# A change to a kernel

A Trainium2 kernel in Tile. Each change is traced through the code before it is run; then its result is given, and at the end why.

## The inputs

From the reference program:

~~~python
D_MODEL = 1024
BATCH = 1
SEQ = 512
DEPTH = 2
MIX_WIDTH = D_MODEL // 2
N_BRANCH = 3
NORM_EPS = 1e-6
SGU_GROUPS = 4
SGU_CHUNK = 128
SGU_WIDTH = MIX_WIDTH
SGU_GROUP_DIM = SGU_WIDTH // SGU_GROUPS
SWA_HEADS = 8
SWA_KV_HEADS = 2
SWA_HEAD_DIM = MIX_WIDTH // SWA_HEADS
SWA_GROUP = SWA_HEADS // SWA_KV_HEADS
WINDOW = 128
ROPE_THETA = 500000.0
ROPE_DIM = SWA_HEAD_DIM // 4
DN_HEADS = 4
DN_HEAD_DIM = MIX_WIDTH // DN_HEADS
DN_CONV = 4
DN_CHUNK = 64
D_FF = ((8 * D_MODEL // 3 + 255) // 256) * 256
IN_WIDTHS = (SGU_WIDTH, SGU_WIDTH,
             SWA_HEADS * SWA_HEAD_DIM, SWA_KV_HEADS * SWA_HEAD_DIM, SWA_KV_HEADS * SWA_HEAD_DIM,
             3 * MIX_WIDTH, MIX_WIDTH, DN_HEADS, DN_HEADS,
             N_BRANCH * D_MODEL)
IN_COLS = sum(IN_WIDTHS)
kernel_name = 'hybrid_gated_parallel_mixers'
_first_inputs = setup_inputs
~~~

The reference program's inputs, by name, type and shape:

~~~text
x: float32 [1, 512, 1024]
positions: int32 [1, 512]
attn_norm: float32 [2, 1024]
w_in: float32 [2, 1024, 6920]
sgu_ln_g: float32 [2, 512]
sgu_ln_b: float32 [2, 512]
sgu_w: float32 [2, 4, 128, 128]
sgu_b: float32 [2, 4, 128]
attn_sinks: float32 [2, 8]
dn_conv_w: float32 [2, 4, 1536]
dn_a_log: float32 [2, 4]
dn_dt_bias: float32 [2, 4]
dn_norm: float32 [2, 128]
w_branch: float32 [2, 3, 512, 1024]
w_out: float32 [2, 1024, 1024]
ffn_norm: float32 [2, 1024]
w_gate_up: float32 [2, 1024, 5632]
w_down: float32 [2, 2816, 1024]
final_norm: float32 [1024]
~~~

## The kernel

This version passes the check below. Parts that the changes do not touch are left out, as marked.

~~~python
import math
from contextlib import ExitStack, nullcontext
import numpy as np
import concourse.bass as bass
import concourse.tile as tile
from concourse import mybir
from concourse._compat import with_exitstack
F32 = mybir.dt.float32
F32R = mybir.dt.float32r
I32 = mybir.dt.int32
AF = mybir.ActivationFunctionType
ALU = mybir.AluOpType
PE = mybir.EngineType.PE
AX = mybir.AxisListType
P = 128
T = 512
NCH = T // P
D = 1024
KT = D // P
DEPTH = 2
FF = 2816
KF = FF // P
EPS = 1e-6
HEAD_PERM = [0, 4, 1, 5, 2, 6, 3, 7]
LEVELS = [16, 32]
CI_QKV, CI_U, CI_Q, CI_V, CI_Z, CI_G = 0, 12, 16, 20, 24, 28
N_CI = 52
PAGES = {"kv": 2, "aq": 4, "fm": 12, "zg": 4, "gv": 4, "ax": 8, "la": 8, "kd": 4, "gt": 4}
BANKS = {"pa": 2, "pd": 2}
N_ROT = 5
PRIO = 6000
def f32_bits(v, bits):
    m, e = math.frexp(v)
    return math.ldexp(round(m * (1 << bits)), e - bits)
class Issue:
    def __init__(self):
        self.now = 0.0
        self.events = {}
        self.streams = []
    def spawn(self, rank, gen, delay=0.0):
        self.streams.append([rank, len(self.streams), gen, self.now + delay, None])
        self.streams.sort(key=lambda s: s[:2])
    def set(self, name, delay=0.0):
        self.events[name] = self.now + delay
    def run(self):
# ... lines 46 to 71 left out
def hybrid_kernel(ctx, tc, x0, pos, wi, wkv, wb, wo, wg, wd, gn, convw, lngb, sguw, sgub,
                  sinks, alog, dtb, dnn, out, depth=DEPTH, dbg=None):
    nc = tc.nc
    PSUM = bass.MemoryType.PSUM
    dbg = dbg or {}
    const = ctx.enter_context(tc.tile_pool(name="const", bufs=1))
    lay = ctx.enter_context(tc.tile_pool(name="lay", bufs=1))
    base = ctx.enter_context(tc.tile_pool(name="base", bufs=1))
    wst = ctx.enter_context(tc.tile_pool(name="wst", bufs=3))
    psum = ctx.enter_context(tc.tile_pool(name="psum", bufs=4, space=PSUM))
    dram = ctx.enter_context(tc.tile_pool(name="dram", bufs=1, space=bass.MemoryType.DRAM))
    uid = [0]
    def nm(s):
        uid[0] += 1
        return f"{s}_{uid[0]}"
    pools = {}
    def pg(tag, name, shape=(P, T), dt=F32):
        return pools["mix"].tile(list(shape), dt, tag=tag, name=nm(name), bufs=PAGES[tag])
    def rot(name):
        return base.tile([P, T], F32, tag="rot", name=nm(name), bufs=N_ROT)
    def mm_bank():
        return psum.tile([P, 512], F32, tag="mm", name=nm("mm"))
    def bank(tag):
        return psum.tile([P, 512], F32, tag=tag, name=nm(tag), bufs=BANKS[tag])
    def cst(shape, name, dt=F32):
        return const.tile(shape, dt, name=name, tag=name)
    def wload(src, n=1024, ahead=True):
        st = wst.tile([P, 1024], F32, tag="st", name=nm("st"), bufs=2)
        hi = wst.tile([P, 1024], F32R, tag="wh", name=nm("wh"))
        lo = wst.tile([P, 1024], F32R, tag="wl", name=nm("wl"))
        with tc.high_priority() if ahead else nullcontext():
            nc.sync.dma_start(st[:, :n], src)
            nc.scalar.copy(hi[:, :n], st[:, :n])
            nc.vector.tensor_tensor(lo[:, :n], st[:, :n], hi[:, :n].bitcast(F32), ALU.subtract)
        return hi, lo
    xp = tc.tile_pool(name="x0", bufs=1, reuse_waits="tile")
# ... lines 108 to 111 left out
    for k in range(KT):
        if k % 2 == 0 and k < 6:
            kv0.append(wload(wkv[0, k // 2], 528, False))
        xt = x0p.tile([P, T], F32, name=f"x0_{k}")
# ... lines 116 to 118 left out
    ones = cst([P, P], "ones")
    nc.gpsimd.memset(ones, 1.0)
    def tri(name, pattern, base_, cm, cmp):
        t = cst([P, P], name)
        nc.gpsimd.affine_select(t, ones, pattern=pattern, compare_op=cmp, fill=0.0, base=base_,
                                channel_multiplier=cm)
        return t
    ident = tri("ident", [[1, P]], 0, -1, ALU.is_equal)
    tri_le = tri("tri_le", [[1, P]], 0, -1, ALU.is_ge)
    tri_gt = tri("tri_gt", [[-1, P]], 0, 1, ALU.is_gt)
    blk = {}
    tmp = tc.tile_pool(name="tmpc", bufs=1, reuse_waits="tile")
    tmpc = tmp.__enter__()
    for b in (16, 32, 64):
        t = cst([P, P], f"blk{b}") if b == 16 else tmpc.tile([P, P], F32, name=f"blk{b}")
# ... lines 134 to 146 left out
    amask = cst([P, 2, P], "amask")
    zer = tmpc.tile([P, P], F32, name="zer")
# ... lines 149 to 160 left out
    def rope_tables():
        with tc.tile_pool(name="rope", bufs=1) as rp:
            pi32 = rp.tile([P, NCH], I32, name="pi32")
            nc.sync.dma_start(pi32, pos)
            pf = rp.tile([P, NCH], F32, name="pf")
            nc.vector.tensor_copy(pf, pi32)
            inv = rp.tile([P, NCH, 8], F32, name="inv")
            for j in range(8):
                nc.vector.memset(inv[:, :, j:j + 1], float(np.float32(500000.0) ** np.float32(-(2 * j) / 16.0)))
            ang = rp.tile([P, NCH, 8], F32, name="ang")
            nc.vector.tensor_tensor(ang, inv, pf.unsqueeze(2).broadcast_to([P, NCH, 8]), ALU.mult)
            magic = 12582912.0
            n = rp.tile([P, NCH, 8], F32, name="n")
            nh = rp.tile([P, NCH, 8], F32, name="nh")
# ... lines 175 to 188 left out
            w = rp.tile([P, NCH, 8], F32, name="w")
# ... lines 190 to 194 left out
    MM = 0.215
    def fm_acc(ps, w, off, xs, first, last):
        wh, wl = w
        for i, (xh, xl) in enumerate(xs):
            sl = slice(off + i * P, off + (i + 1) * P)
            nc.tensor.matmul(ps, lhsT=wh[:, sl], rhs=xh, start=first and i == 0, stop=False)
            nc.tensor.matmul(ps, lhsT=wh[:, sl], rhs=xl, start=False, stop=False)
            nc.tensor.matmul(ps, lhsT=wl[:, sl], rhs=xh, start=False, stop=last and i == len(xs) - 1)
            yield 3 * MM, 0.0
    def fm_tile(src, xs):
        ps = mm_bank()
        yield from fm_acc(ps, wload(src), 0, xs, True, True)
        return ps
# ... lines 208 to 222 left out
    def split_hl(k):
        return (base.tile([P, T], F32R, tag=f"hH{k}", name=nm("hH")),
                base.tile([P, T], F32R, tag=f"hL{k}", name=nm("hL")))
    class Norm:
        def __init__(self, gi, final=False, split=KT - 1):
            self.gi = gi
            self.final = final
            self.split = split
            self.accs = []
            self.xs = []
# ... lines 233 to 248 left out
            if self.final:
                nc.gpsimd.tensor_scalar(xt, xt, g, 1.0, ALU.mult, ALU.mult)
        def finish(self):
            ps = bank("pa")
            for c in range(NCH):
                nc.tensor.matmul(ps[:, c:c + 1], lhsT=self.accs[0][:, c * P:(c + 1) * P], rhs=ones[:, 0:1],
                                 start=True, stop=True)
            ms = base.tile([P, NCH], F32, tag="ms", name=nm("ms"), bufs=2)
            nc.vector.tensor_scalar(ms, ps[:, :NCH], 1.0 / D, EPS, ALU.mult, ALU.add)
            self.rst = base.tile([P, NCH], F32, tag="rst", name=nm("rst"), bufs=2)
            nc.gpsimd.tensor_tensor(self.rst, ms, nhalf[:, :NCH], ALU.pow)
            dg = rot("dg")
            nc.vector.tensor_tensor(dg.rearrange("p (c t) -> p c t", c=NCH),
                                    ident.unsqueeze(1).broadcast_to([P, NCH, P]),
                                    self.rst.unsqueeze(2).broadcast_to([P, NCH, P]), ALU.mult)
            yield 4 * MM, 3.0
            pr = bank("pa")
            nc.tensor.matmul(pr, lhsT=ones, rhs=dg, start=True, stop=True)
            self.rep = base.tile([P, T], F32, tag="rep", name=nm("rep"))
            nc.scalar.copy(self.rep, pr)
            issue.set(f"rep{self.gi}")
            yield 4 * MM, 0.0
    xscr = dram.tile([KT, P, T], F32, name="xscr")
    def dump(name, ap):
        if name in dbg:
            nc.sync.dma_start(dbg[name], ap)
    def layer(l, norm, first=None):
        issue.spawn(0, norm.finish(), 0.0 if first else 4.0)
        xs = norm.xs
        mix = tc.tile_pool(name=f"mix{l}", bufs=1, reuse_waits="tile")
        pools["mix"] = mix.__enter__()
        def lp(shape, name, src, pool=lay):
            t = pool.tile(shape, F32, tag=name, name=nm(name))
            nc.sync.dma_start(t, src)
            return t
# ... lines 284 to 289 left out
        nsnk = lay.tile([P, 8], F32, tag="nsnk", name=nm("nsnk"))
        nc.vector.tensor_scalar(nsnk, snk, -1.0, None, ALU.mult)
        def br_tiles(th, tl):
            return ([pg(th, "brH", dt=F32R) for i in range(4)], [pg(tl, "brL", dt=F32R) for i in range(4)])
        kraw = pg("kv", "kraw", [P, NCH, P])
        ba = lay.tile([P, NCH, 8], F32, tag="ba", name=nm("ba"))
# ... lines 296 to 299 left out
        rst8 = lay.tile([P, NCH], F32, tag="rst8", name=nm("rst8"))
        nc.vector.tensor_scalar(rst8, rst, 0.125, None, ALU.mult)
        rsth = lay.tile([P, NCH], F32, tag="rsth", name=nm("rsth"))
# ... lines 303 to 308 left out
        def small(name, n=16, bufs=1):
            return lay.tile([P, n], F32, tag=name, name=nm(name), bufs=bufs)
        def v44(t):
            return t.rearrange("p (c h) -> p c h", h=4)
        bet = small("bet")
# ... lines 314 to 334 left out
        nc.vector.scalar_tensor_tensor(spl, spl, 2.0, sx, ALU.mult, ALU.add)
        ea = small("ea", 4)
        nc.scalar.activation(ea, al, AF.Exp)
        nc.vector.tensor_scalar(ea, ea, -1.0, None, ALU.mult)
        gg = small("gg")
        nc.vector.tensor_tensor(v44(gg), v44(spl), ea.unsqueeze(1).broadcast_to([P, NCH, 4]), ALU.mult)
        pgs = bank("pa")
        for i, lt in enumerate((tri_le, tri_gt, ones)):
            nc.tensor.matmul(pgs[:, 16 * i:16 * i + 16], lhsT=lt, rhs=gg, start=True, stop=True)
        ex = small("ex", 48)
        nc.scalar.activation(ex, pgs[:, :48], AF.Exp)
        egc, ekd, ecd = ex[:, 0:16], ex[:, 16:32], ex[:, 32:48]
        negc = small("negc")
        nc.vector.tensor_scalar(negc, egc, -1.0, None, ALU.mult)
        dump("gg", gg)
        dump("ex", ex)
        dump("bet", bet)
        def dn_conv(which, h, name):
            ti = which * 4 + h
            dst = pg("fm", name)
            ps = yield from fm_tile(wi[l, CI_QKV + ti], xs)
            pre = rot("pre")
            nc.vector.tensor_tensor(pre, ps, rep, ALU.mult)
            cv = rot("cv")
            nc.scalar.activation(cv, pre, AF.Copy, scale=cw[:, ti, 3:4])
            for i in (2, 1, 0):
                n = 3 - i
                nc.vector.scalar_tensor_tensor(cv[:, n:], pre[:, :T - n], cw[:, ti, i:i + 1], cv[:, n:],
                                               ALU.mult, ALU.add)
            nc.scalar.activation(pre, cv, AF.Tanh, scale=0.5)
            nc.vector.scalar_tensor_tensor(dst, pre, 1.0, cv, ALU.add, ALU.mult)
            return dst
        def h2(t):
            return t.rearrange("p (h i) -> p h i", h=2)
        def bc(m):
            return m.unsqueeze(1).broadcast_to([P, 2, P])
        halves = []
        def hb():
            if halves:
                return halves.pop()
            t = bank("pd")
            halves.append(t[:, 256:512])
            return t[:, 0:256]
        def hs(hl):
            return slice(hl * P, (hl + 1) * P)
        blkscr = dram.tile([16, 16 * 1032], F32, name=nm("blkscr"), tag="blkscr")
        class Delta:
            def __init__(self, gi, wk):
                self.gi, self.wk = gi, wk
                self.kd = [pg("kd", "kd") for _ in range(2)]
                self.k, self.q, self.v = [], [], []
                self.la, self.ssq, self.sj, self.nk = [], {}, {}, {}
                self.S = [None]
                self.U = {}
            def wt(self, shape, name, bufs=1):
                return self.wk.tile(shape, F32, tag=name, name=nm(name), bufs=bufs)
            def col(self, c):
                return 4 * c + 2 * self.gi
            def decay(self):
                for c in range(NCH):
                    col = self.col(c)
                    lg = self.wt([P, 2, P], "Tm", 2)
                    for hl in range(2):
                        nc.gpsimd.tensor_scalar(lg[:, hl, :], tri_gt, gg[:, col + hl:col + hl + 1], 1.0,
                                                ALU.mult, ALU.mult)
                    yield 0.0, 1.2
                    la = pg("la", "la", [P, 2, 2, P])
                    ps = hb()
                    for hl in range(2):
                        nc.tensor.matmul(ps[:, hs(hl)], lhsT=lg[:, hl, :], rhs=tri_le, start=True, stop=True)
                    nc.scalar.activation(la[:, :, 1, :], h2(ps), AF.Exp)
                    nc.gpsimd.tensor_tensor(la[:, :, 1, :], la[:, :, 1, :], bc(tri_le), ALU.mult)
                    self.la.append(la)
                    yield 2 * MM, 1.0
            def keys(self):
                wt = self.wt
                for hl in range(2):
                    yield f"k{l}{2 * self.gi + hl}"
                for c in range(NCH):
                    tk = slice(c * P, (c + 1) * P)
                    col = self.col(c)
                    la = self.la[c]
                    pt, pgm = hb(), hb()
                    for hl in range(2):
                        nc.tensor.transpose(pt[:, hs(hl)], self.k[hl][:, tk], ident)
                    for hl in range(2):
                        nc.tensor.matmul(pgm[:, hs(hl)], lhsT=self.k[hl][:, tk], rhs=self.k[hl][:, tk],
                                         start=True, stop=True)
                    ss = wt([P, 2], "ss", 2)
                    jk = wt([P, P], "ojk", 1)
                    for hl in range(2):
                        nc.scalar.activation(jk, pt[:, hs(hl)], AF.Square, accum_out=ss[:, hl:hl + 1])
                    nc.vector.tensor_scalar(ss, ss, 4 * EPS, None, ALU.add)
                    nk = wt([P, 2], "nk", 8)
                    nc.gpsimd.tensor_tensor(nk, ss, half[:, :2], ALU.pow)
                    sj = wt([P, 2], "sj", 8)
                    nc.vector.reciprocal(sj, ss)
                    nc.vector.tensor_tensor(sj, sj, bet[:, col:col + 2], ALU.mult)
                    kds = wt([P, 2], "kds", 2)
                    nc.vector.tensor_tensor(kds, sj, ekd[:, col:col + 2], ALU.mult)
                    self.sj[c], self.nk[c] = sj, nk
                    for hl in range(2):
                        nc.vector.scalar_tensor_tensor(la[:, hl, 0, :], pgm[:, hs(hl)], sj[:, hl:hl + 1],
                                                       la[:, hl, 1, :], ALU.mult, ALU.mult)
                    m = 8 * self.gi + 2 * c
                    nc.gpsimd.dma_start(blkscr[m:m + 2, :P * P].rearrange("h (j i) -> j h i", i=P), la[:, :, 0, :])
                    for hl in range(2):
                        nc.vector.tensor_scalar(self.kd[hl][:, tk], pt[:, hs(hl)], kds[:, hl:hl + 1], None, ALU.mult)
                    yield 3 * MM, 1.2
            def queries(self):
# ... lines 445 to 447 left out
                for c in range(NCH):
                    tk = slice(c * P, (c + 1) * P)
                    la = self.la[c]
                    pq, pgm = hb(), hb()
                    for hl in range(2):
                        nc.tensor.transpose(pq[:, hs(hl)], self.q[hl][:, tk], ident)
                    for hl in range(2):
                        nc.tensor.matmul(pgm[:, hs(hl)], lhsT=self.k[hl][:, tk], rhs=self.q[hl][:, tk],
                                         start=True, stop=True)
                    ss = wt([P, 2], "ssq", 8)
                    jk = wt([P, P], "ojk", 1)
# ... lines 459 to 466 left out
            def values(self):
                for hl in range(2):
                    yield f"v{l}{2 * self.gi + hl}"
                for c in range(NCH):
                    tk = slice(c * P, (c + 1) * P)
                    pt = hb()
                    for hl in range(2):
                        nc.tensor.transpose(pt[:, hs(hl)], self.v[hl][:, tk], ident)
                    for hl in range(2):
                        nc.scalar.activation(self.v[hl][:, tk], pt[:, hs(hl)], AF.Copy,
                                             scale=self.nk[c][:, hl:hl + 1])
                    yield MM, 1.0
            def solve(self, c):
# ... lines 480 to 488 left out
                for b in LEVELS:
                    py = hb()
                    for hl in range(2):
                        nc.tensor.matmul(py[:, hs(hl)], lhsT=la[:, hl, 0, :], rhs=Tm[:, hl, :], start=True, stop=True)
                    ys = wt([P, 2, P], "ys", 2)
                    nc.vector.tensor_tensor(ys, h2(py), bc(lmt[b]), ALU.mult)
                    yield 2 * MM, 0.9
                    pz = hb()
                    if b == 16:
                        for hl in range(2):
                            nc.tensor.matmul(pz[:, hs(hl)], lhsT=U[:, hl, :], rhs=ys[:, hl, :], start=True, stop=True)
                        nc.vector.tensor_tensor(Tm, Tm, h2(pz), ALU.subtract)
                        U = wt([P, 2, P], "U", 6)
                        for hl in range(2):
                            nc.vector.transpose(U[:, hl, :], Tm[:, hl, :])
                    else:
                        pw = hb()
                        for hl in range(2):
                            nc.tensor.matmul(pw[0:64, hl * 64:(hl + 1) * 64], lhsT=U[0:64, hl, 0:64],
                                             rhs=ys[0:64, hl, 0:64], start=True, stop=True)
                            nc.tensor.matmul(pz[:, hs(hl)], lhsT=ys[:, hl, :], rhs=U[:, hl, :], start=True, stop=True)
                        nc.vector.tensor_tensor(Tm[0:64, :, 0:64], Tm[0:64, :, 0:64],
                                                pw[0:64, 0:128].rearrange("p (h i) -> p h i", h=2), ALU.subtract)
# ... lines 512 to 529 left out
            def solves(self):
                for c in range(NCH):
                    if c >= 3:
                        yield f"o{l}{self.gi}{c - 3}"
                    yield f"blocks{l}"
                    yield from self.solve(c)
            def scan(self):
                for hl in range(2):
                    yield f"z{l}"
                for c in range(NCH):
# ... lines 540 to 559 left out
                    if c < NCH - 1:
# ... lines 561 to 567 left out
                        else:
                            for hl in range(2):
                                nc.vector.scalar_tensor_tensor(Sn[:, hl, :], S[:, hl, :],
                                                               ecd[:, col + hl:col + hl + 1],
                                                               pS[:, hs(hl)], ALU.mult, ALU.add)
                        self.S.append(Sn)
                    o_ = U
                    if c > 0:
                        pq = hb()
                        for hl in range(2):
                            nc.tensor.matmul(pq[:, hs(hl)], lhsT=self.q[hl][:, tk], rhs=S[:, hl, :],
                                             start=True, stop=True)
                        nc.vector.tensor_tensor(o_, h2(pq), egc[:, col:col + 2].unsqueeze(2).broadcast_to([P, 2, P]),
                                                ALU.mult)
                    pa = hb()
                    for hl in range(2):
                        nc.tensor.matmul(pa[:, hs(hl)], lhsT=la[:, hl, 1, :], rhs=y[:, hl, :], start=True, stop=True)
                    if c > 0:
                        nc.vector.tensor_tensor(o_, h2(pa), o_, ALU.add)
                    else:
                        nc.scalar.copy(o_, h2(pa))
                    ms = wt([P, 2], "oms", 2)
                    jk = wt([P, P], "ojk", 1)
# ... lines 591 to 601 left out
        def blocks(wk):
            def wt(shape, name):
                return wk.tile(shape, F32, tag=name, name=nm(name))
            nx = wt([P, 16, 16], "nx")
            nc.gpsimd.dma_start(nx, blkscr.rearrange("m (n r) -> m n r", r=2064)[:, :, 0:2048]
                                .rearrange("m n (j x) -> (m n) j x", x=P)[:, :, 0:16])
            nc.vector.tensor_scalar(nx, nx, -1.0, None, ALU.mult)
            tb = wt([P, 16, 16], "tb")
            nc.gpsimd.memset(tb, 0.0)
            nc.gpsimd.memset(tb.rearrange("p a b -> p (a b)")[:, 0:256:17], 1.0)
            prd = wt([P, 240], "prd")
            for i in range(1, 16):
                v = prd[:, :i * i].rearrange("p (c k) -> p c k", k=i)
                nc.vector.tensor_tensor(v, tb[:, 0:i, 0:i].rearrange("p k c -> p c k"),
                                        nx[:, 0:i, i].unsqueeze(1).broadcast_to([P, i, i]), ALU.mult)
                nc.vector.tensor_reduce(tb[:, i, 0:i], v, axis=AX.X, op=ALU.add)
            ub = nx
            nc.vector.tensor_copy(ub, tb.rearrange("p i c -> p c i"))
            cc = wt([P, 2, 16, 16], "cols")
            for i, t in enumerate((tb, ub)):
                sc_ = dram.tile([P, 256], F32, name=nm("sc"), tag=f"sc{i}")
                nc.gpsimd.dma_start(sc_, t.rearrange("p a b -> p (a b)"))
                nc.gpsimd.dma_start(cc[:, i], sc_.rearrange("(m n) (i c) -> (n i) m c", n=8, c=16))
            return cc
        def gelu2(x):
            w = rot("gw")
            nc.scalar.activation(w, x, AF.Square)
            nc.vector.scalar_tensor_tensor(w, w, 1.0 / 0.044715, x, ALU.add, ALU.mult)
            nc.scalar.activation(w, w, AF.Tanh, scale=0.044715 * math.sqrt(2.0 / math.pi))
            nc.vector.scalar_tensor_tensor(x, w, 1.0, x, ALU.add, ALU.mult)
        def sgu_params():
            wsT = pg("kd", "wsT", [P, 4, P])
            nc.sync.dma_start(wsT, sguw[l])
            nc.gpsimd.tensor_tensor(wsT, wsT, tri_le.unsqueeze(1).broadcast_to([P, 4, P]), ALU.mult)
            off = pg("kd", "off", [P, 4, P])
            nc.sync.dma_start(off, sgub[l])
            ps = bank("pa")
            nc.tensor.matmul(ps, lhsT=ones, rhs=wsT.rearrange("p g t -> p (g t)"), start=True, stop=True)
            for g in range(4):
                nc.vector.scalar_tensor_tensor(off[:, g, :], ps[:, hs(g)], lnc[:, 4 + g:5 + g], off[:, g, :],
                                               ALU.mult, ALU.add)
            return wsT, off
        def v_proj():
            banks = yield from tm_group([wi[l, CI_V + j] for j in range(4)], 512, xs)
            for c in range(NCH):
                gv = pg("gv", "gv", [P, T])
                nc.scalar.activation(gv, banks[c], AF.Copy, scale=rst[:, c:c + 1])
                gelu2(gv)
                vns.append(gv)
                issue.set(f"gv{l}{c}", 4.0 + 2.5 * c)
        def u_proj():
            for m in range(4):
                ps = yield from fm_tile(wi[l, CI_U + m], xs)
                u = pg("gt", "u", [P, T])
                nc.vector.tensor_tensor(u, ps, rep, ALU.mult)
                gelu2(u)
                us.append(u)
            issue.set(f"u{l}", 5.0)
        def sgu():
# ... lines 661 to 664 left out
            for c in range(NCH):
                yield f"gv{l}{c}"
                gv = vns[c]
                st6 = lay.tile([P, 6], F32, tag="st6", name=nm("st6"), bufs=2)
                nc.vector.bn_stats(st6, gv)
                mv = lay.tile([P, 2], F32, tag="mv", name=nm("mv"), bufs=2)
                nc.vector.bn_aggr(mv, st6)
                rs = lay.tile([P, 1], F32, tag="rs", name=nm("rs"), bufs=2)
                nc.vector.tensor_scalar(rs, mv[:, 1:2], 4 * EPS, None, ALU.add)
                nc.gpsimd.tensor_tensor(rs, rs, nhalf[:, 0:1], ALU.pow)
                nc.vector.tensor_scalar(gv, gv, mv[:, 0:1], rs, ALU.subtract, ALU.mult)
                yield 0.0, 3.5
                pm = bank("pa")
                for g in range(4):
                    nc.tensor.matmul(pm[:, hs(g)], lhsT=gv[:, hs(g)], rhs=wsT[:, g, :], start=True, stop=True)
                for g in range(4):
                    nc.vector.scalar_tensor_tensor(gv[:, hs(g)], pm[:, hs(g)], lnc[:, g:g + 1], off[:, g, :],
                                                   ALU.mult, ALU.add)
                yield 4 * MM, 1.0
# ... lines 684 to 693 left out
        def q_proj():
            banks = yield from tm_group([wi[l, CI_Q + j] for j in range(4)], 512, xs)
            for c in range(NCH):
                qk = pg("aq", "aq", [P, 8, 64])
                nc.scalar.activation(qk.rearrange("p h d -> p (h d)"), banks[c], AF.Copy,
                                     scale=rst8[:, c:c + 1])
                qks.append(qk)
            issue.set(f"aq{l}", 3.0)
        def rope(t, co, si, n, name):
            x4 = t[:, :, 0:16].rearrange("p h (a d) -> p h a d", a=2)
            ra = lay.tile([P, 8, 2, 8], F32, tag="ra", name=nm("ra"))[:, :n]
            rb = lay.tile([P, 8, 2, 8], F32, tag="rb", name=nm("rb"))[:, :n]
            nc.gpsimd.tensor_tensor(ra, x4, co.unsqueeze(2).broadcast_to([P, n, 2, 8]), ALU.mult)
            nc.gpsimd.tensor_tensor(rb, x4, si.unsqueeze(2).broadcast_to([P, n, 2, 8]), ALU.mult)
            nc.gpsimd.tensor_tensor(x4[:, :, 0, :], ra[:, :, 0, :], rb[:, :, 1, :], ALU.subtract)
            nc.gpsimd.tensor_tensor(x4[:, :, 1, :], ra[:, :, 1, :], rb[:, :, 0, :], ALU.add)
        def attn_prep():
# ... lines 711 to 713 left out
            for hk in range(2):
                rope(kraw.rearrange("p c (h d) -> p c h d", h=2)[:, :, hk, :], cosT, sinT, NCH, "k")
            yield 0.0, 3.0
            pk = bank("pa")
            for c in range(NCH):
                nc.tensor.transpose(pk[:, hs(c)], kraw[:, c, :], ident)
            kT = pg("ax", "kT", [P, NCH, P])
            nc.scalar.copy(kT, pk.rearrange("p (c t) -> p c t", c=NCH))
            qT.append(kT)
            yield 2 * MM, 0.0
            yield f"aq{l}"
            for c in range(NCH):
# ... lines 726 to 729 left out
                if c >= 2:
                    yield f"at{l}0{c - 2}"
                    yield f"at{l}1{c - 2}"
                pq = bank("pa")
                for j in range(4):
                    nc.tensor.transpose(pq[:, hs(j)], qk[:, 2 * j:2 * j + 2, :].rearrange("p h d -> p (h d)"), ident)
                t = pg("ax", "qT", [P, 4, P])
                nc.scalar.copy(t, pq.rearrange("p (j t) -> p j t", j=4))
                qT.append(t)
                issue.set(f"qT{l}{c}", 1.0)
                yield 2 * MM, 0.0
        def attn_pair(qk, qT, kT, c, j):
            def small2(name, n=2):
                return lay.tile([P, n], F32, tag=name, name=nm(name), bufs=4)
            c0 = max(c - 1, 0)
            nb = c - c0 + 1
            w = nb * P
            sk = nsnk[:, 2 * j:2 * j + 2]
            pl = bank("pa")
            mxv = small2("mxv")
            pr = pg("ax", "pr", [P, 2, 256])
            for a in range(2):
                rows = slice(a * 64, (a + 1) * 64)
                o = pl[:, a * 256:a * 256 + w]
                nc.tensor.matmul(o.rearrange("p (b t) -> p b t", t=P), lhsT=qT[rows, j, :],
                                 rhs=kT[rows, c0:c + 1, :], start=True, stop=True)
                nc.vector.tensor_tensor_reduce(pr[:, a, :w], o, amask[:, 2 - nb:, :].rearrange("p b t -> p (b t)"),
                                               1.0, -3e38, ALU.add, ALU.max, accum_out=mxv[:, a:a + 1])
            ng = small2("ng")
            nc.vector.scalar_tensor_tensor(ng, mxv, -1.0, sk, ALU.mult, ALU.min)
            es, rsum = small2("es"), small2("rsum")
            nc.vector.tensor_tensor(es, ng, sk, ALU.subtract)
            for a in range(2):
                nc.scalar.activation(pr[:, a, :w], pr[:, a, :w], AF.Exp, bias=ng[:, a:a + 1],
                                     accum_out=rsum[:, a:a + 1])
            nc.scalar.activation(es, es, AF.Exp)
            yield nb * 2 * MM, 2.4
            pp = bank("pa")
            for a in range(2):
                for bb in range(nb):
                    nc.tensor.transpose(pp[:, hs(a * nb + bb)], pr[:, a, bb * P:(bb + 1) * P], ident)
            pT = pg("ax", "pT", [P, 4, P])
            nc.scalar.copy(pT[:, :2 * nb, :], pp[:, :2 * w].rearrange("p (i t) -> p i t", t=P))
            nc.vector.tensor_tensor(rsum, rsum, es, ALU.add)
            nc.vector.reciprocal(rsum, rsum)
            yield nb * MM, 1.0
            po = bank("pa")
            for a in range(2):
                for bb in range(nb):
                    nc.tensor.matmul(po[:, a * 64:(a + 1) * 64], lhsT=pT[:, a * nb + bb, :],
                                     rhs=vt[:, c0 + bb, a * 64:(a + 1) * 64], start=bb == 0, stop=bb == nb - 1)
            nc.vector.tensor_tensor(qk[:, 2 * j:2 * j + 2, :], po[:, :P].rearrange("p (h d) -> p h d", h=2),
                                    rsum.unsqueeze(2).broadcast_to([P, 2, 64]), ALU.mult)
            yield nb * 2 * MM, 0.2
        def attention(s):
            for c in range(NCH):
                yield f"qT{l}{c}"
                for j in (s, s + 2):
                    yield from attn_pair(qks[c], qT[c + 1], qT[0], c, j)
                issue.set(f"at{l}{s}{c}")
        def to_branch(key, srcs, tags, events):
            for e in events:
                yield e
            bH, bL = br[key] = br_tiles(*tags)
            for i, s in enumerate(srcs):
                pt = bank("pa")
                for c in range(NCH):
                    nc.tensor.transpose(pt[:, hs(c)], s(i, c), ident)
                nc.scalar.copy(bH[i], pt)
                nc.vector.tensor_tensor(bL[i], pt, bH[i].bitcast(F32), ALU.subtract)
                yield 2 * MM, 1.0
            issue.set(f"{key}{l}", 1.0)
        merged = [None] * KT
        gts = {}
        def gate(bi, m, tag):
            pgt = yield from fm_tile(wi[l, CI_G + bi * KT + m], xs)
            gt = pg(tag, "gt")
            with tc.high_priority():
                nc.vector.tensor_tensor(gt, pgt, rep, ALU.mult)
                nc.scalar.activation(gt, gt, AF.Tanh, scale=0.5)
            gts[bi, m] = gt
        def branch(bi, key, first):
            w = None
            for m in range(KT):
# ... lines 814 to 828 left out
        def z_proj():
            banks = yield from tm_group([wi[l, CI_Z + j] for j in range(4)], 512, xs)
            for c in range(NCH):
                z = zg[c]
                nc.scalar.activation(z, banks[c], AF.Tanh, scale=rsth[:, c:c + 1])
                nc.vector.scalar_tensor_tensor(z, z, 1.0, banks[c], ALU.add, ALU.mult)
                zv = z.rearrange("p (h e) -> p h e", h=4)
                nc.vector.scalar_tensor_tensor(zv, zv, rsth[:, c:c + 1], dn.unsqueeze(1).broadcast_to([P, 4, P]),
                                               ALU.mult, ALU.mult)
            issue.set(f"z{l}")
        def keys_done():
            for e in d:
                yield f"kk{l}{e.gi}"
            cols.append(blocks(dw))
            issue.set(f"blocks{l}", 24.0)
        def dn_stream(e):
            yield from e.decay()
            yield from e.keys()
            issue.set(f"kk{l}{e.gi}")
        def qv_stream(e):
            yield f"kk{l}{e.gi}"
            yield from e.queries()
            yield from e.values()
            yield from e.scan()
        zg = [pg("zg", "zg", [P, T]) for c in range(NCH)]
        qks, qT, vns, us, br, cols = [], [], [], [], {}, []
        dwp = tc.tile_pool(name=f"dw{l}", bufs=1, reuse_waits="tile")
        dw = dwp.__enter__()
        d = [Delta(gi, dw) for gi in range(2)]
        for e in d:
            issue.spawn(2, dn_stream(e), 6.0)
            issue.spawn(3, e.solves())
            issue.spawn(1, qv_stream(e))
        issue.spawn(4, keys_done())
        issue.spawn(5, attn_prep())
        for i in range(2):
            issue.spawn(6, attention(i))
# ... lines 866 to 919 left out
        with tc.tile_pool(name=f"ffn{l}", bufs=1, reuse_waits="tile") as fp:
# ... lines 921 to 923 left out
            for i in range(KF):
# ... lines 925 to 934 left out
                ah = fp.tile([P, T], F32R, tag=f"aH{i}", name=nm("aH"))
                al_ = fp.tile([P, T], F32R, tag=f"aL{i}", name=nm("aL"))
# ... lines 937 to 941 left out
            for m in range(KT):
# ... lines 943 to 946 left out
                if last:
                    xt = fp.tile([P, T], F32, tag=f"xf{m}", name=nm("xf"))
# ... lines 949 to 963 left out
    norm = Norm(0, split=4)
# ... lines 965 to 967 left out
    issue = Issue()
    def layers(norm):
        for l in range(depth):
            norm = yield from layer(l, norm, kv0 if l == 0 else None)
# ... lines 972 to 974 left out
def _tiles_fm(w):
    K, C = w.shape
    return w.reshape(K // P, P, C // P, P).transpose(2, 1, 0, 3).reshape(C // P, P, K)
def _tiles_tm(w):
    K, C = w.shape
    return w.reshape(K // (2 * P), 2, P, C).transpose(0, 2, 1, 3).reshape(K // (2 * P), P, 2 * C)
def _rep(a):
    return np.ascontiguousarray(np.broadcast_to(a[..., None, :], a.shape[:-1] + (P,) + a.shape[-1:]))
def _layout(x, positions, attn_norm, w_in, sgu_ln_g, sgu_ln_b, sgu_w, sgu_b, attn_sinks, dn_conv_w, dn_a_log,
            dn_dt_bias, dn_norm, w_branch, w_out, ffn_norm, w_gate_up, w_down, final_norm):
    L = w_in.shape[0]
# ... lines 986 to 992 left out
        wkv.append(_tiles_tm(np.concatenate([k, vb, be, a], axis=1)))
# ... lines 994 to 1017 left out
_ORDER = ["x0", "pos", "wi", "wkv", "wb", "wo", "wg", "wd", "gn", "convw", "lngb", "sguw", "sgub", "sinks",
          "alog", "dtb", "dnn"]
def kernel(**inputs):
# ... lines 1021 to 1025 left out
    for name in _ORDER:
        a = np.ascontiguousarray(lay[name])
        arrays[f"in_{name}"] = a
        args.append(nc.dram_tensor(f"in_{name}", a.shape, mybir.dt.from_np(a.dtype), kind="ExternalInput").ap())
    out = nc.dram_tensor("out", (KT, P, T), F32, kind="ExternalOutput").ap()
# ... lines 1031 to 1036 left out
~~~

## The check

Each version is built for the chip and then run in the instruction-level simulator with its race detector on. The run must end, and the outputs must be finite and agree with the reference within bounds. A version can fail by a data race, a semaphore race, a deadlock, NaN or inf, wrong values, a read of memory that it has not written, or a refusal by the build. The simulator fills memory that was never written with NaN and refuses most reads of bytes that still belong to an earlier tile. Tile gives a tile its slot at its first write; tiles of one tag take their slots in the order in which the code first writes them, while other ready work may be reordered; a deadlock over slots is found when the kernel is built.

## Change 1, to the kernel above

~~~diff
--- before.py
+++ after.py
@@ -26,9 +26,10 @@
 CI_QKV, CI_U, CI_Q, CI_V, CI_Z, CI_G = 0, 12, 16, 20, 24, 28
 N_CI = 52
 PAGES = {"kv": 2, "aq": 4, "fm": 12, "zg": 4, "gv": 4, "ax": 8, "la": 8, "kd": 4, "gt": 4}
-BANKS = {"pa": 2, "pd": 2}
+BANKS = {"px": 4}
 N_ROT = 5
-PRIO = 6000
+GG = 8.0
+BLOCKS = 32.0
 def f32_bits(v, bits):
     m, e = math.frexp(v)
     return math.ldexp(round(m * (1 << bits)), e - bits)
@@ -249,7 +250,7 @@
             if self.final:
                 nc.gpsimd.tensor_scalar(xt, xt, g, 1.0, ALU.mult, ALU.mult)
         def finish(self):
-            ps = bank("pa")
+            ps = bank("px")
             for c in range(NCH):
                 nc.tensor.matmul(ps[:, c:c + 1], lhsT=self.accs[0][:, c * P:(c + 1) * P], rhs=ones[:, 0:1],
                                  start=True, stop=True)
@@ -262,7 +263,7 @@
                                     ident.unsqueeze(1).broadcast_to([P, NCH, P]),
                                     self.rst.unsqueeze(2).broadcast_to([P, NCH, P]), ALU.mult)
             yield 4 * MM, 3.0
-            pr = bank("pa")
+            pr = bank("px")
             nc.tensor.matmul(pr, lhsT=ones, rhs=dg, start=True, stop=True)
             self.rep = base.tile([P, T], F32, tag="rep", name=nm("rep"))
             nc.scalar.copy(self.rep, pr)
@@ -273,7 +274,7 @@
         if name in dbg:
             nc.sync.dma_start(dbg[name], ap)
     def layer(l, norm, first=None):
-        issue.spawn(0, norm.finish(), 0.0 if first else 4.0)
+        issue.spawn(0, norm.finish(), 12.0 if first else 4.0)
         xs = norm.xs
         mix = tc.tile_pool(name=f"mix{l}", bufs=1, reuse_waits="tile")
         pools["mix"] = mix.__enter__()
@@ -338,17 +339,19 @@
         nc.vector.tensor_scalar(ea, ea, -1.0, None, ALU.mult)
         gg = small("gg")
         nc.vector.tensor_tensor(v44(gg), v44(spl), ea.unsqueeze(1).broadcast_to([P, NCH, 4]), ALU.mult)
-        pgs = bank("pa")
-        for i, lt in enumerate((tri_le, tri_gt, ones)):
-            nc.tensor.matmul(pgs[:, 16 * i:16 * i + 16], lhsT=lt, rhs=gg, start=True, stop=True)
-        ex = small("ex", 48)
-        nc.scalar.activation(ex, pgs[:, :48], AF.Exp)
+        ex, negc = small("ex", 48), small("negc")
         egc, ekd, ecd = ex[:, 0:16], ex[:, 16:32], ex[:, 32:48]
-        negc = small("negc")
-        nc.vector.tensor_scalar(negc, egc, -1.0, None, ALU.mult)
-        dump("gg", gg)
-        dump("ex", ex)
-        dump("bet", bet)
+        def decays():
+            pgs = bank("px")
+            for i, lt in enumerate((tri_le, tri_gt, ones)):
+                nc.tensor.matmul(pgs[:, 16 * i:16 * i + 16], lhsT=lt, rhs=gg, start=True, stop=True)
+            nc.scalar.activation(ex, pgs[:, :48], AF.Exp)
+            nc.vector.tensor_scalar(negc, egc, -1.0, None, ALU.mult)
+            dump("gg", gg)
+            dump("ex", ex)
+            dump("bet", bet)
+            yield 3 * MM, 0.0
+        issue.spawn(1, decays(), GG)
         def dn_conv(which, h, name):
             ti = which * 4 + h
             dst = pg("fm", name)
@@ -368,13 +371,11 @@
             return t.rearrange("p (h i) -> p h i", h=2)
         def bc(m):
             return m.unsqueeze(1).broadcast_to([P, 2, P])
-        halves = []
         def hb():
-            if halves:
-                return halves.pop()
-            t = bank("pd")
-            halves.append(t[:, 256:512])
-            return t[:, 0:256]
+            return bank("px")[:, :256]
+        def hb2():
+            t = bank("px")
+            return t[:, :256], t[:, 256:]
         def hs(hl):
             return slice(hl * P, (hl + 1) * P)
         blkscr = dram.tile([16, 16 * 1032], F32, name=nm("blkscr"), tag="blkscr")
@@ -414,7 +415,7 @@
                     tk = slice(c * P, (c + 1) * P)
                     col = self.col(c)
                     la = self.la[c]
-                    pt, pgm = hb(), hb()
+                    pt, pgm = hb2()
                     for hl in range(2):
                         nc.tensor.transpose(pt[:, hs(hl)], self.k[hl][:, tk], ident)
                     for hl in range(2):
@@ -448,7 +449,7 @@
                 for c in range(NCH):
                     tk = slice(c * P, (c + 1) * P)
                     la = self.la[c]
-                    pq, pgm = hb(), hb()
+                    pq, pgm = hb2()
                     for hl in range(2):
                         nc.tensor.transpose(pq[:, hs(hl)], self.q[hl][:, tk], ident)
                     for hl in range(2):
@@ -493,7 +494,7 @@
                     ys = wt([P, 2, P], "ys", 2)
                     nc.vector.tensor_tensor(ys, h2(py), bc(lmt[b]), ALU.mult)
                     yield 2 * MM, 0.9
-                    pz = hb()
+                    pz, pw = hb2()
                     if b == 16:
                         for hl in range(2):
                             nc.tensor.matmul(pz[:, hs(hl)], lhsT=U[:, hl, :], rhs=ys[:, hl, :], start=True, stop=True)
@@ -502,7 +503,6 @@
                         for hl in range(2):
                             nc.vector.transpose(U[:, hl, :], Tm[:, hl, :])
                     else:
-                        pw = hb()
                         for hl in range(2):
                             nc.tensor.matmul(pw[0:64, hl * 64:(hl + 1) * 64], lhsT=U[0:64, hl, 0:64],
                                              rhs=ys[0:64, hl, 0:64], start=True, stop=True)
@@ -572,17 +572,15 @@
                                                                pS[:, hs(hl)], ALU.mult, ALU.add)
                         self.S.append(Sn)
                     o_ = U
-                    if c > 0:
-                        pq = hb()
-                        for hl in range(2):
+                    pq, pa = hb2()
+                    for hl in range(2):
+                        nc.tensor.matmul(pa[:, hs(hl)], lhsT=la[:, hl, 1, :], rhs=y[:, hl, :], start=True, stop=True)
+                        if c > 0:
                             nc.tensor.matmul(pq[:, hs(hl)], lhsT=self.q[hl][:, tk], rhs=S[:, hl, :],
                                              start=True, stop=True)
+                    if c > 0:
                         nc.vector.tensor_tensor(o_, h2(pq), egc[:, col:col + 2].unsqueeze(2).broadcast_to([P, 2, P]),
                                                 ALU.mult)
-                    pa = hb()
-                    for hl in range(2):
-                        nc.tensor.matmul(pa[:, hs(hl)], lhsT=la[:, hl, 1, :], rhs=y[:, hl, :], start=True, stop=True)
-                    if c > 0:
                         nc.vector.tensor_tensor(o_, h2(pa), o_, ALU.add)
                     else:
                         nc.scalar.copy(o_, h2(pa))
@@ -635,7 +633,7 @@
             nc.gpsimd.tensor_tensor(wsT, wsT, tri_le.unsqueeze(1).broadcast_to([P, 4, P]), ALU.mult)
             off = pg("kd", "off", [P, 4, P])
             nc.sync.dma_start(off, sgub[l])
-            ps = bank("pa")
+            ps = bank("px")
             nc.tensor.matmul(ps, lhsT=ones, rhs=wsT.rearrange("p g t -> p (g t)"), start=True, stop=True)
             for g in range(4):
                 nc.vector.scalar_tensor_tensor(off[:, g, :], ps[:, hs(g)], lnc[:, 4 + g:5 + g], off[:, g, :],
@@ -674,7 +672,7 @@
                 nc.gpsimd.tensor_tensor(rs, rs, nhalf[:, 0:1], ALU.pow)
                 nc.vector.tensor_scalar(gv, gv, mv[:, 0:1], rs, ALU.subtract, ALU.mult)
                 yield 0.0, 3.5
-                pm = bank("pa")
+                pm = bank("px")
                 for g in range(4):
                     nc.tensor.matmul(pm[:, hs(g)], lhsT=gv[:, hs(g)], rhs=wsT[:, g, :], start=True, stop=True)
                 for g in range(4):
@@ -714,7 +712,7 @@
             for hk in range(2):
                 rope(kraw.rearrange("p c (h d) -> p c h d", h=2)[:, :, hk, :], cosT, sinT, NCH, "k")
             yield 0.0, 3.0
-            pk = bank("pa")
+            pk = bank("px")
             for c in range(NCH):
                 nc.tensor.transpose(pk[:, hs(c)], kraw[:, c, :], ident)
             kT = pg("ax", "kT", [P, NCH, P])
@@ -730,7 +728,7 @@
                 if c >= 2:
                     yield f"at{l}0{c - 2}"
                     yield f"at{l}1{c - 2}"
-                pq = bank("pa")
+                pq = bank("px")
                 for j in range(4):
                     nc.tensor.transpose(pq[:, hs(j)], qk[:, 2 * j:2 * j + 2, :].rearrange("p h d -> p (h d)"), ident)
                 t = pg("ax", "qT", [P, 4, P])
@@ -745,15 +743,16 @@
             nb = c - c0 + 1
             w = nb * P
             sk = nsnk[:, 2 * j:2 * j + 2]
-            pl = bank("pa")
+            pl = bank("px")
             mxv = small2("mxv")
             pr = pg("ax", "pr", [P, 2, 256])
             for a in range(2):
                 rows = slice(a * 64, (a + 1) * 64)
-                o = pl[:, a * 256:a * 256 + w]
-                nc.tensor.matmul(o.rearrange("p (b t) -> p b t", t=P), lhsT=qT[rows, j, :],
+                nc.tensor.matmul(pl[:, a * 256:a * 256 + w].rearrange("p (b t) -> p b t", t=P), lhsT=qT[rows, j, :],
                                  rhs=kT[rows, c0:c + 1, :], start=True, stop=True)
-                nc.vector.tensor_tensor_reduce(pr[:, a, :w], o, amask[:, 2 - nb:, :].rearrange("p b t -> p (b t)"),
+            for a in range(2):
+                nc.vector.tensor_tensor_reduce(pr[:, a, :w], pl[:, a * 256:a * 256 + w],
+                                               amask[:, 2 - nb:, :].rearrange("p b t -> p (b t)"),
                                                1.0, -3e38, ALU.add, ALU.max, accum_out=mxv[:, a:a + 1])
             ng = small2("ng")
             nc.vector.scalar_tensor_tensor(ng, mxv, -1.0, sk, ALU.mult, ALU.min)
@@ -764,7 +763,7 @@
                                      accum_out=rsum[:, a:a + 1])
             nc.scalar.activation(es, es, AF.Exp)
             yield nb * 2 * MM, 2.4
-            pp = bank("pa")
+            pp = bank("px")
             for a in range(2):
                 for bb in range(nb):
                     nc.tensor.transpose(pp[:, hs(a * nb + bb)], pr[:, a, bb * P:(bb + 1) * P], ident)
@@ -773,7 +772,7 @@
             nc.vector.tensor_tensor(rsum, rsum, es, ALU.add)
             nc.vector.reciprocal(rsum, rsum)
             yield nb * MM, 1.0
-            po = bank("pa")
+            po = bank("px")
             for a in range(2):
                 for bb in range(nb):
                     nc.tensor.matmul(po[:, a * 64:(a + 1) * 64], lhsT=pT[:, a * nb + bb, :],
@@ -792,7 +791,7 @@
                 yield e
             bH, bL = br[key] = br_tiles(*tags)
             for i, s in enumerate(srcs):
-                pt = bank("pa")
+                pt = bank("px")
                 for c in range(NCH):
                     nc.tensor.transpose(pt[:, hs(c)], s(i, c), ident)
                 nc.scalar.copy(bH[i], pt)
@@ -840,7 +839,7 @@
             for e in d:
                 yield f"kk{l}{e.gi}"
             cols.append(blocks(dw))
-            issue.set(f"blocks{l}", 24.0)
+            issue.set(f"blocks{l}", BLOCKS)
         def dn_stream(e):
             yield from e.decay()
             yield from e.keys()
@@ -856,7 +855,7 @@
         dw = dwp.__enter__()
         d = [Delta(gi, dw) for gi in range(2)]
         for e in d:
-            issue.spawn(2, dn_stream(e), 6.0)
+            issue.spawn(2, dn_stream(e), GG)
             issue.spawn(3, e.solves())
             issue.spawn(1, qv_stream(e))
         issue.spawn(4, keys_done())
~~~

### Trace

1. The diff in order.
 - BANKS: tags pa and pd (2 banks each) become px with 4. PRIO goes; GG = 8.0 and BLOCKS = 32.0 arrive.
 - `finish`: its two banks become px; the first-layer spawn delay goes from 0 to 12.
 - `pgs`, the writes of `ex` and `negc`, and the dumps move into a generator `decays`, rank 1, delay GG.
 - `hb` returns the first half of a fresh bank; `hb2` returns both halves of one bank; `halves` is gone.
 - keys, queries, solve and scan take pairs from `hb2`. In scan the `pa` matmuls move before the read of `pq`.
 - sgu, attention and `to_branch` use px. `attn_pair` issues both logit matmuls before both reduces.
 - The blocks event delay becomes BLOCKS and the `dn_stream` delay becomes GG.

2. PSUM space. `psum` has bufs=4 for "mm", and px adds 4. A tile is [P, 512] fp32, 2048 bytes, one bank. 4 + 4 = 8 banks, the number the Trainium skill gives for PSUM; before it was 4 + 2 + 2 = 8. It fits exactly.

3. Names. Does any printed line still use "pa", "pd", `halves` or PRIO? Each printed `bank("pa")` has a hunk, `bank("pd")` and `halves` stood only in `hb`, and PRIO has no printed use. `pw = hb()` is removed where `pz, pw = hb2()` now binds it. The local `o` of `attn_pair` has no later use. Unseen uses in omitted lines cannot be judged.

4. Does anything read `ex` or `negc` before `decays` writes them? `egc, ekd, ecd` are only slices, so taking them early reads nothing. First reader: `keys`, with `ekd[:, col:col + 2]`. `keys` runs after `decay` in `dn_stream`, spawned later at rank 2 with delay GG. `decays` was spawned earlier at rank 1 with the same delay, so its due time is no later, and `streams.sort` places it ahead. `run` is left out, but rank sorting points to the lower rank being served first. In addition `keys` first yields on `k{l}..` events, which need projections. `scan` reads `egc` and `ecd` behind `kk{l}`, set only after `keys`. The writer is traced first, so Tile records a true dependency.

5. `gg` is still written in the layer body before the spawn, and `decay` reads only `gg`, `tri_gt` and `tri_le`. `ex` and `negc` have one slot each in `lay`. In layer 1 the first write waits for layer 0's readers, which belong to layer 0's `decays`, `keys` and `scan`, work its branches need. No later reader of the old tile is printed.

6. Does the 12.0 delay let someone use `norm.rst` or `norm.rep` before they exist? `finish` ends with `issue.set(f"rep{self.gi}")`, an event that exists to be waited for. The waiting line sits in omitted lines 296 to 299 or nearby. Layer 1 already runs with 4.0, so the body cannot assume an immediate `finish`. What can be seen does not contradict the change.

7. `dg` is a `rot` page held over `yield 4 * MM, 3.0`, with N_ROT = 5. Could five other rot pages be traced in that gap? `dn_conv` takes its pages after a `fm_tile` and multiplies by `rep`, which this same `finish` produces; `gelu2` needs scaled projections. Those users come after `finish`, so the gap stays free in the printed code.

8. Slot deadlock in px. A px first write can deadlock only when four earlier px tiles are all still open, each with an accessor that has to wait for that write or for work behind it. So which tiles stay open across a yield?
 - `finish`: `ps` is read by `ms` before the yield; `pr` by the copy before the yield.
 - `decays`: `pgs` is read by the Exp before its yield.
 - keys: `pt`/`pgm` are one bank, all reads before the yield.
 - solve, b=16: `py` is read into `ys` before the yield, then `pz` is read by the subtract. At b=32, `pz` and `pw` share one bank; `pw` is read in the printed subtract, and the rest of `pz` is in omitted lines.
 - attention: `pl`, `pp`, `po` are each read before the following yield.
 - `to_branch`, sgu, `attn_prep`: one bank, read before the yield.
 So one segment normally opens one or two banks of four and closes them. The old leftover half, which did stay open over yields, is gone. Scan may open a bank for `pS` and one for `pq, pa`; still under four as printed.

9. Other tags under the new timing. "ax" has 8: kT, at most two live qT because of the `at{l}..{c - 2}` waits, two pr and two pT make 7. "Tm" and "ys" have 2 for two solve streams; `decay`'s use of "Tm" ends before `blocks{l}`, which follows both `kk`. `U` and `nk`/`sj` are limited by the `o{l}..` events and by 8 buffers for 2 × 4 chunks. These limits hang on events, not on GG or BLOCKS, so a delay of 32 instead of 24 only moves the order.

10. Written bits with two halves in one bank. The Trainium skill's PSUM page says a `first_mm` matmul clears the bits of the whole bank on its quadrants, but not the data, and that this breaks a group still accumulating. In keys the transposes and matmuls into `pt` and `pgm` are single matmuls with start and stop. In solve, `pw` (partitions 0-63, columns 256-383) and `pz` are interleaved, each also single. In scan, `pa` and `pq` alternate per hl, each single. Nothing accumulates, so the cleared bits cost nothing. `po` accumulates over bb, but alone in its bank, one column range finished before the next.

11. Bank collisions. In keys, ScalarE reads `pt` and VectorE reads `pgm` and `pt` in the same bank. Both halves belong to one tile, and Tile serializes two engines on one bank of a tensor. The same covers `pq`/`pa`, where TensorE now writes both before VectorE reads either, and the two matmuls of `pl`. Different tiles that are live together never share a bank.

12. Values in scan. `o_ = U`: formerly `o_` was written before the `pa` matmuls, now after. Those matmuls read `la` and `y`. Even if `y` shared storage with U, reading it earlier would be harmless, and the sums are unchanged. At c=0 `pq` is never written and never read; `o_` comes from `nc.scalar.copy(o_, h2(pa))`. At c=1 to 3 `S` exists, as the `pq` matmuls sit under `c > 0`. At solve b=16 `pw` is likewise untouched.

13. `attn_pair` values: for c=0, w=128, so halves at columns 0-127 and 256-383 are written and the same ranges reduced. For c=3, w=256, the two fill the bank. `accum_out` and the mask are the same. Operands stay legal: GpSimd touches no px bank in any hunk.

14. Weighing. No fault follows from the printed lines. The riskiest new access is the read of `ekd` after its writer moved into `decays`; `issue.spawn(1, decays(), GG)` standing before `issue.spawn(2, dn_stream(e), GG)` closes it. The remaining doubt is a slot cycle in px through an omitted segment of solve, scan or queries, or from the changed trace order. The forecast is a pass.

Verdict before the run: it passes the check (chance of passing: 79 in 100).

### Result

The version failed with a data race.

~~~text
PsumBankConflict: PSUM bank conflict (core 0): PE WRITE(px_485_2256) and the earlier PE WRITE(px_485_2256) both use PSUM bank 4, partitions 0-31, and nothing orders them: the earlier instruction is PE instruction #894 and engine PE is only synchronized with PE instructions through #887. PSUM collision: two Tensor Engine matmuls from different row tiles (stationary operands at SBUF partitions 0 and 64, tiling mode 64x128) write the same PSUM bank quadrant (partitions 0-127 and 0-127) without ordering. The PE array runs different row tiles of one tiling mode concurrently; on trn2 this is NRT error 1004 (PSUM_COLLISION) at 4 or more fp32 columns per matmul and silently wrong sums at 1-2 columns.
Prior Instruction I-2259 :  PE Matmult wait:S[Activation_49]>=183 out=[dt.float32@px_485_2256_set:[[512, 128], [1, 128]]] in=[dt.float32@kT_211_1098_set:[[512, 64], [1, 128]], dt.float32@qT_482_2242_set:[[512, 64], [1, 128]]] start_tensor_calc=True stop_tensor_calc=True tile_size=(64, 128) tile_position=(0, 0) 
Current Instruction I-2260 :  PE Matmult out=[dt.float32@px_485_2256_set+256:[[512, 128], [1, 128]]] in=[dt.float32@kT_211_1098_set+32768:[[512, 64], [1, 128]], dt.float32@qT_482_2242_set+32768:[[512, 64], [1, 128]]] start_tensor_calc=True stop_tensor_calc=True tile_size=(64, 128) tile_position=(64, 0)  update:S[PE_49]+=2
~~~

## Trying a fix

In `attn_pair`, I-2259 writes columns 0-127 of px_485_2256 from `rows` 0-63, and I-2260 writes columns 256-383 from `rows` 64-127. The width of 128 means c=0. The tile positions (0, 0) and (64, 0) are different row tiles of mode 64x128, in one bank. PE waited only through #887, while I-2259 is #894. Formerly the reduce of a=0 stood between them: it followed the first matmul, and the second had to wait for it. Splitting the loop `for a in range(2):` removed that chain, and Tile adds nothing beyond queue order between two TensorE accesses. A repair can supply either an order or separate banks. Two px tiles keep the change's grouping of matmuls before reduces. The printed `pw` matmuls all start at partition 0, so they do not pair two row tiles.

~~~diff
--- before.py
+++ after.py
@@ -744,13 +744,13 @@
             w = nb * P
             sk = nsnk[:, 2 * j:2 * j + 2]
-            pl = bank("px")
+            pl = [bank("px") for a in range(2)]
             mxv = small2("mxv")
             pr = pg("ax", "pr", [P, 2, 256])
             for a in range(2):
                 rows = slice(a * 64, (a + 1) * 64)
-                nc.tensor.matmul(pl[:, a * 256:a * 256 + w].rearrange("p (b t) -> p b t", t=P), lhsT=qT[rows, j, :],
+                nc.tensor.matmul(pl[a][:, :w].rearrange("p (b t) -> p b t", t=P), lhsT=qT[rows, j, :],
                                  rhs=kT[rows, c0:c + 1, :], start=True, stop=True)
             for a in range(2):
-                nc.vector.tensor_tensor_reduce(pr[:, a, :w], pl[:, a * 256:a * 256 + w],
+                nc.vector.tensor_tensor_reduce(pr[:, a, :w], pl[a][:, :w],
                                                amask[:, 2 - nb:, :].rearrange("p b t -> p (b t)"),
                                                1.0, -3e38, ALU.add, ALU.max, accum_out=mxv[:, a:a + 1])
~~~

Each row tile now writes its own bank, so the two matmuls may overlap safely, and a later tile in either slot waits for the reduce. The px count stays 4 and PSUM stays at 8 banks. A logit segment opens two px tiles and both are read before its yield, so no slot cycle follows from printed lines. The remaining risk is a second conflict that this one hid, most likely in the left-out part of `solve`, or wrong timing of the left-out streams. Chance of passing: 84 in 100.

The patched version passed the check.

The run confirms that two px tiles per logit segment cure the conflict without an added order: the banks differ, and both matmuls still stand ahead of both reduces. The price is two of the four px banks for the segment, each at most half filled. A pass does not rule out collisions beyond the check, and the patched version was not run on a chip. No other printed place needs this mend.

## Why change 1 failed

Two TensorE writes from different row tiles of one tiling mode may not be in flight together in one bank and quadrant. The PSUM page of the Trainium skill gives this rule, quotes AWS that the ordering is left to software, and reports error 1004 for such writes at 4 or more fp32 columns.

A chip can be expected to fault as well. This version on a chip: not run.

The trace in hindsight. Step 11 went wrong. It said "Tile serializes two engines on one bank of a tensor" and then "The same covers `pq`/`pa`, where TensorE now writes both before VectorE reads either, and the two matmuls of `pl`". That rule concerns two engines; both writers of `pl` are TensorE, and between them only queue order remains. The step never asked which array rows each matmul uses, though `rows = slice(a * 64, (a + 1) * 64)` was printed.

Step 13 returned to `attn_pair` and checked columns, values, the mask and GpSimd's operands, but not the row tiles. Step 10 looked at written bits in shared banks, not at row tiles. For `pq`/`pa` the conclusion stands on other grounds: those operands span all 128 partitions. Step 14 then drew a false sum: "No fault follows from the printed lines" does not hold, and the two matmuls of `attn_pair`, not the read of `ekd`, were the riskiest new access. The patched version changes only where those matmuls write and what the reduces read, and it passes with the `ekd` read as it was.

To carry over. When a change leaves matmuls that write the same quadrant of one PSUM bank with no wait between them, compare the partitions of their SBUF operands: different row tiles of one tiling mode need an ordering between them, a bank or quadrant each, or operands on one row tile, and a reader on another engine that used to stand between them may have been the only ordering.
